# A change to a kernel

A Trainium2 kernel in raw Bass. Each change is traced through the code before it is run; then its result is given, and at the end why.

## The inputs

From the reference program:

~~~python
D_MODEL = 2048
BATCH = 1
SEQ = 256
DEPTH = 1
CHUNK = 64
Q_BLOCK = 128
D_MIX = D_MODEL
HGRN_WIDTH = D_MIX // 2
HGRN_DK = 128
HGRN_HEADS = HGRN_WIDTH // HGRN_DK
HGRN_DV = HGRN_WIDTH // HGRN_HEADS
FOX_WIDTH = D_MIX - HGRN_WIDTH
FOX_HEAD_DIM = 128
FOX_HEADS = FOX_WIDTH // FOX_HEAD_DIM
D_FF = ((8 * D_MODEL // 3 + 255) // 256) * 256
CONV_WIDTH = 3
EPS = 1e-6
FOX_GATE_BIAS_OFFSET = 2.0
IN_SIZES = (HGRN_HEADS * HGRN_DK, HGRN_HEADS * HGRN_DK, HGRN_WIDTH, HGRN_WIDTH,
            FOX_WIDTH, FOX_WIDTH, FOX_WIDTH, FOX_HEADS)
D_IN = sum(IN_SIZES)
DEPTH_2 = 2
N_MEM = 256
N_A_LAYERS = DEPTH_2 // 2
N_B_LAYERS = DEPTH_2 - N_A_LAYERS
HEAD_DIM = 128
MIX_WIDTH = D_MODEL
MEM_HEADS = 4
MEM_WIDTH = MEM_HEADS * HEAD_DIM
BRANCH_WIDTH = MIX_WIDTH - MEM_WIDTH
POOL_WINDOWS = (2, 4, 8, 16)
N_POOL_GROUPS = len(POOL_WINDOWS)
POOL_GROUP = BRANCH_WIDTH // N_POOL_GROUPS
MOBA_HEADS = BRANCH_WIDTH // HEAD_DIM
MOBA_BLOCK = 256
MOBA_TOPK = 3
Q_CHUNK = 64
def setup_inputs(seed=0):
    out = dict(first_inputs(seed))
    for name, value in second_inputs(seed + 1).items():
        if name != "x":
            out[name + "_2"] = value
    return out
def setup_inputs(seed=0):
    import zlib
    import numpy as np
    out = dict(_drawn_inputs(seed))
    spreads = {}
    factors = {'norm1_gain': 2.711,
     'hgrn_norm_gain': 6.517,
     'fox_gate_bias': 3.856,
     'norm2_gain': 4.063,
     'ffn_conv_b': 6.037,
     'final_norm_gain': 2.738,
     'mem_2': 3.74,
     'w_mem_kv_2': 3.602,
     'pool_scale_2': 8.0}
    for name, (base, spread) in spreads.items():
        noise = np.random.default_rng([zlib.crc32(name.encode()), seed]).standard_normal(out[name].shape)
        drawn = base * np.exp(spread * noise) if base else spread * noise
        out[name] = __import__('jax').numpy.asarray(drawn.astype(out[name].dtype))
    for name, factor in factors.items():
        out[name] = (out[name] * factor).astype(out[name].dtype)
    return out
~~~

## The kernel

This version passes the check below. Parts that the changes do not touch are left out, as marked.

~~~python
import concourse.bass as bass
from concourse import mybir
from contextlib import ExitStack
F32 = mybir.dt.float32
F32R = mybir.dt.float32r
BF16 = mybir.dt.bfloat16
U32 = mybir.dt.uint32
ALU = mybir.AluOpType
ACT = mybir.ActivationFunctionType
AX = mybir.AxisListType
P = 128
TOK = 256
TT = TOK // P
D = 2048
KT = D // P
HG = 1024
HH = HG // P
# ... lines 18 to 20 left out
FB = DFF // P
# ... lines 22 to 25 left out
PG = 3
WINDOWS = (2, 4, 8, 16)
PAD = 16
EPS = 1e-6
# ... lines 30 to 33 left out
SLOT = 2048
RAWS = 4
# ... lines 36 to 40 left out
        self.source, self.mats, self.form, self.rhs = source, mats, form, rhs
        self.tile0, self.chunk0 = first
        self.end = (self.tile0 + chunks * tpc, self.chunk0 + chunks)
def program(nc, A):
    ctx = ExitStack()
    with ctx:
        def sb(name, shape, dt=F32):
            return ctx.enter_context(nc.sbuf_tensor(name, shape, dt))
        def sem(name):
            return ctx.enter_context(nc.semaphore(name))
        ident = sb("ident", [P, P])
# ... lines 52 to 54 left out
        rowsel = sb("rowsel", [P, 6])
        headsel = sb("headsel", [P, HH])
        plainsel = sb("plainsel", [P, 2])
# ... lines 58 to 60 left out
        colv = sb("colv", [P, 321])
        convp = sb("convp", [P, FB, 4])
        epsr = sb("epsr", [P, 1])
# ... lines 64 to 66 left out
        lb = sb("lb", [P, HH])
        omlb = sb("omlb", [P, HH])
        lbt = sb("lbt", [P, 4, HH])
# ... lines 70 to 74 left out
        ssq = sb("ssq", [P, TT, 4])
        ssum = sb("ssum", [P, TT])
        nrs = sb("nrs", [P, 4, TT])
        nnm = sb("nnm", [P, TT])
# ... lines 79 to 85 stand in the diff
        K = 1024
        def at(name, kib, shape, dt=F32):
            return nc.alloc_sbuf_tensor_at(name, shape, dt, offset=base + int(kib * K))
        raw = at("raw", 0, [P, RAWS, SLOT])
        hl_ring = at("hl_ring", 32, [P, RINGS, 2, SLOT], F32R)
        hi, lo = hl_ring[:, :, 0, :], hl_ring[:, :, 1, :]
        xt = at("xt", 96, [P, TT, D])
        ahl = at("ahl", 112, [P, KT, 2, TOK], F32R)
# ... lines 94 to 100 stand in the diff
        memh, meml = memhl[:, :, 0, :], memhl[:, :, 1, :]
        normx = at("normx", 80, [P, TT, D])
        rowbuf = at("rowbuf", 176, [P, 2, D])
        ytmp = at("ytmp", 192, [P, 2, 512])
# ... lines 105 to 107 left out
        vrows = at("vrows", 192, [P, 3, P])
# ... lines 109 to 112 left out
        fwhi = at("fwhi", 176, [P, KT, P], F32R)
        fwlo = at("fwlo", 184, [P, KT, P], F32R)
# ... lines 115 to 123 left out
        def blocks(t, n=8):
            return t.rearrange("p (b t) -> p b t", t=TOK)
# ... lines 126 to 130 left out
        G = ctx.enter_context(nc.psum_tensor("G", [P, 4, 512], F32))
        SB = ctx.enter_context(nc.psum_tensor("SB", [P, 2, 512], F32))
        TB = ctx.enter_context(nc.psum_tensor("TB", [P, 512], F32))
        OB = ctx.enter_context(nc.psum_tensor("OB", [P, 512], F32))
        XP = [SB[:, 0, :], SB[:, 1, :], TB[:, :], OB[:, :]]
        memop = nc.dram_tensor("memop_scratch", (P, KT * 2 * TOK), F32R, kind="Internal").ap()
        memkv = nc.dram_tensor("memkv_scratch", (2, P, SLOT), F32, kind="Internal").ap()
        raw_loaded = [sem(f"raw_loaded{s}") for s in range(RAWS)]
        hi_ready, lo_ready, tile_used = sem("hi_ready"), sem("lo_ready"), sem("tile_used")
# ... lines 140 to 153 stand in the diff
        mem_saved, mem_back, row_loaded, res_seq = (sem("mem_saved"), sem("mem_back"), sem("row_loaded"), sem("res_seq"))
        fw_loaded, fb_loaded, fw_hi, fw_lo = sem("fw_loaded"), sem("fb_loaded"), sem("fw_hi"), sem("fw_lo")
        fg_done, fg_seq, fg_act, fw_zero = sem("fg_done"), sem("fg_seq"), sem("fg_act"), sem("fw_zero")
        sel_seq, gate_seq, fg_bias = sem("sel_seq"), sem("gate_seq"), sem("fg_bias")
        f_hi, f_lo, g_silu = sem("f_hi"), sem("f_lo"), sem("g_silu")
# ... lines 159 to 161 left out
        r_sq, r_stat, r_ln, r_rstd, r_seq, r_hi, r_lo = (sem("r_sq"), sem("r_stat"), sem("r_ln"), sem("r_rstd"),
                                                  sem("r_seq"), sem("r_hi"), sem("r_lo"))
        conv_c, conv_1, conv_2, conv_s, h_hi, h_lo = (
            sem("conv_c"), sem("conv_1"), sem("conv_2"), sem("conv_s"), sem("h_hi"), sem("h_lo"))
        s_sc, s_mx, s_exp, s_inv, s_p, s_t, s_tc, s_o, s_tmp = (
            sem("s_scores"), sem("s_max"), sem("s_exp"), sem("s_inv"), sem("s_probs"), sem("s_probsT"),
            sem("s_probsT_sb"), sem("s_out"), sem("s_out_sb"))
# ... lines 169 to 181 left out
        def std(w, col):
            v = kview(w)
            def source(c, t):
                return v[:, t * 8:t * 8 + 8, col + c * 256:col + (c + 1) * 256]
            return source
        def ffn_source(half):
            vg, vu = kview(A["w_ffn_gate"]), kview(A["w_ffn_up"])
            def source(c, t):
                n0 = half * HB * P + (c // 2) * 256
                return (vu if c % 2 else vg)[:, t * 8:t * 8 + 8, n0:n0 + 256]
# ... lines 192 to 194 left out
            def source(c, t):
                k = half * HB + 4 * t
                return v[:, k:k + min(4, HB - 4 * t), c * 512:(c + 1) * 512]
# ... lines 198 to 206 left out
            def source(c, t):
                return v[:, 4 * turn[t]:4 * turn[t] + 4, col + c * 512:col + (c + 1) * 512]
# ... lines 209 to 217 left out
        phases, tiles = {}, []
        at_ = [(0, 0)]
        def add(name, chunks, source, rhs, form="A", tpc=2, size=SLOT, mats=std_mats):
            p = phases[name] = Phase(name, chunks, tpc, size, source, mats, form, rhs, at_[0])
            at_[0] = p.end
            tiles.extend((p, c, t) for c in range(chunks) for t in range(tpc))
        def pairs(hl):
            return lambda k: hl[:, k, :, :]
        def mixed(k):
            return ahl[:, k, :, :] if k < HH else fox_span[:, :, k - HH, :]
        def gathered(k):
            if k >= BB:
# ... lines 230 to 236 stand in the diff
        add("in_fk", 4, std(A["w_in"], 5 * HG), act_ops)
        add("in_fq", 4, std(A["w_in"], 4 * HG), act_ops)
# ... lines 239 to 244 stand in the diff
            add(f"down{half}", 4, down_source(half), h_ops, form="F", tpc=6, size=(SLOT,) * 5 + (SLOT // 2,), mats=down_mats)
        add("mem_k1", 2, std(A["w_mem_kv"][1], 0), act_ops)
        add("in0", 4, std(A["w_in_2"][0], 2 * BR), second_ops)
        add("in0_branch", 6, std(A["w_in_2"][0], 0), second_ops)
# ... lines 249 to 258 left out
        order = list(phases.values())
# ... lines 260 to 271 left out
        def split(eng, act, n):
            if n >= len(tiles):
                return
            size, r, s = tile_size(tiles[n][0], tiles[n][2]), n % RAWS, n % RINGS
            if act:
                eng.wait_ge(raw_loaded[r], (n // RAWS + 1) * 16)
                if n >= RINGS:
                    eng.wait_ge(tile_used, n - RINGS + 1)
                eng.activation(hi[:, s, 0:size], raw[:, r, 0:size], ACT.Copy).then_inc(hi_ready, 1)
            else:
                eng.wait_ge(hi_ready, n + 1)
                eng.tensor_tensor(lo[:, s, 0:size], raw[:, r, 0:size], hi[:, s, 0:size].bitcast(F32),
                                  ALU.subtract).then_inc(lo_ready, 1)
        def cut_phase(eng, act, name, evict, between=None):
            p = phases[name]
            for c in range(p.chunks):
                for t in range(p.tpc):
                    m = c * p.tpc + t
                    split(eng, act, p.tile0 + m + 2)
                    if between is not None:
                        between(m)
# ... lines 293 to 299 stand in the diff
                order = [(mats[b], q) for q in range(len(mats[0][1])) for b in (0, 1)]
# ... lines 301 to 306 stand in the diff
                    eng.matmul(G[:, 2 * pair + b, :], hi[:, s, w], p.rhs(k), start=first and q == 0, stop=False)
                for (b, ks, width, col, first, final), q in order[g:g + 2]:
                    kt, k = ks[q]
                    w = slice(kt * width + col, kt * width + col + P)
# ... lines 311 to 317 stand in the diff
                pair = (p.chunk0 + c) % 2
                for t in range(p.tpc):
# ... lines 320 to 328 left out
                    if t == 0 and p.chunk0 + c >= 2:
                        eng.wait_ge(pair_free[pair], (p.chunk0 + c) // 2)
                    if name.startswith("down") and c == 0:
# ... lines 332 to 338 stand in the diff
                            st, sp = first and q == 0, final and q == len(ks) - 1
                            if p.form == "N":
                                w = slice(kt * width + col, kt * width + col + P)
                                out = G[:, 2 * pair + b // 2, b % 2 * TOK:(b % 2 + 1) * TOK]
                                eng.matmul(out, hi[:, s, w], xhl(k)[:, 0, :], start=st, stop=False)
                                eng.matmul(out, hi[:, s, w], xhl(k)[:, 1, :], start=False, stop=False)
                                last = eng.matmul(out, lo[:, s, w], xhl(k)[:, 0, :], start=False, stop=sp)
# ... lines 346 to 388 left out
        def copy_evict(eng, name, block0, blk=ablk):
# ... lines 390 to 401 left out
        def residual_evict(eng, name, alpha=None, ready=None, stats=False):
            p = phases[name]
            def evict(c):
                chunk_wait(eng, p, c)
                if c == 0 and ready is not None:
                    eng.wait_ge(x_res, ready)
                x = xt[:, :, c * 512:(c + 1) * 512]
                g = 2 * pair_of(p, c)
                if alpha is None:
                    left(eng.tensor_tensor(x, x, G[:, g:g + 2, :], ALU.add), p, c)
                else:
                    left(eng.scalar_tensor_tensor(x, x, alpha, G[:, g:g + 2, :], ALU.mult, ALU.add), p, c)
                if stats:
                    left_wait(eng, p, c)
                    for t in range(TT):
                        eng.bn_stats(lnst[:, t, c, :], x[:, t, :]).then_inc(t_bn, 1)
            return evict
# ... lines 419 to 422 left out
        GAINS = (0, 16, 32, 48)
        HIGHER, LOWER = (ah, ah, o2h, o2h), (al, al, o2l, o2l)
        def squares_evict(eng, name):
            p = phases[name]
            def evict(c):
                left_wait(eng, p, c)
                w = slice(c * 512, (c + 1) * 512)
                for t in range(TT):
                    ins = eng.activation(normx[:, t, w], xt[:, t, w], ACT.Square, accum_out=ssq[:, t, c:c + 1])
# ... lines 432 to 440 stand in the diff
            if u < 3:
# ... lines 442 to 448 stand in the diff
                eng.bn_aggr(lnmv[:, t, :], lnst[:, t, :, :].rearrange("p c s -> p (c s)")).then_inc(t_agg, 1)
            eng.wait_ge(t_agg, first + 2)
        def dve_scale(eng, u):
            if u in (1, 2):
                eng.wait_ge(t_sq, 4 * u)
                eng.tensor_reduce(ssum[:, :], ssq[:, :, :], AX.X, ALU.add).then_inc(t_sum, 1)
# ... lines 455 to 461 stand in the diff
            for t in range(TT):
                if u < 3:
                    ins = eng.tensor_scalar(normx[:, t, :], xt[:, t, :], nrs[:, u, t:t + 1], None, ALU.mult)
                else:
# ... lines 466 to 483 stand in the diff
                    eng.wait_ge(t_y, g + 1)
                    eng.activation(HIGHER[u][:, 2 * g:2 * g + 2, :], blocks(ytmp[:, g % 2, :]), ACT.Copy).then_inc(t_hi, 1)
                    continue
                eng.wait_ge(t_t, 8 * u + g + 1)
                for b in range(2):
                    k = 2 * g + b
                    ins = eng.activation(HIGHER[u][:, k, :], XP[g % 4][:, b * 256:(b + 1) * 256], ACT.Identity,
                                         scale=colv[:, GAINS[u] + k:GAINS[u] + k + 1])
                ins.then_inc(t_hi, 1)
        def dve_turn(eng, u, first):
# ... lines 494 to 533 left out
        FR = 6 * HH
# ... lines 535 to 539 left out
        def pe_heads(eng, H, first=0, end=None):
# ... lines 541 to 580 left out
        def act_heads(eng, H, first=0, end=None):
# ... lines 582 to 601 left out
        def dve_heads(eng, H, first=0, end=None):
# ... lines 603 to 663 left out
        state = [T0[:, 1280 + 384 * b:1664 + 384 * b].rearrange("p (a b) -> p a b", a=3) for b in range(2)]
        QD, KE, GS, OUT = rflat[:, 0, :], rflat[:, 1, :], rflat[:, 3, :], rflat[:, 0, :]
# ... lines 666 to 684 stand in the diff
                q, t = i % 4, i // 4
                sp.dma_start(A["result"][t * P:(t + 1) * P, q * 512:(q + 1) * 512], tok_res(q)[:, t, :]).then_inc(out_stored, 16)
            sp.wait_ge(out_stored, 8 * 16)
        @block.gpsimd
        def _(pool):
            count = [0]
            def link(ins):
# ... lines 692 to 704 stand in the diff
                src = v.rearrange("a (r p) -> (a r) p", p=P)
                pool.dma_start(vrows[r0:r0 + n, tile, :], src).then_inc(vec_loaded, 16)
            link(pool.memset(meanw[:, :], 1.0 / D))
# ... lines 708 to 724 left out
            pool.affine_select(out=rowsel[:, :], in_=rowsel[:, :], compare_op=ALU.is_ge, fill=0.0, base=HH - 1,
                               pattern=[[HH, 6]], channel_multiplier=-1).then_inc(sel_seq, 1)
            for j in range(6):
                pool.dma_start(fbias[j * HH:(j + 1) * HH, :], A["fox_bias"].rearrange("a h -> h a")).then_inc(fb_loaded, 16)
            pool.dma_start(fwraw[:, :, :], A["w_in"][:, 7 * HG:7 * HG + HH].rearrange("(t p) n -> p t n", p=P))\
                .then_inc(fw_loaded, 16)
            pool.wait_ge(vec_t, 1)
            pool.memset(fwhi[:, :, :].bitcast(F32), 0.0).then_inc(fw_zero, 1)
            pool.memset(fwlo[:, :, :].bitcast(F32), 0.0).then_inc(fw_zero, 1)
            def store(l, half):
                pool.dma_start(memkv[l][:, half * 1024:(half + 1) * 1024], stage[:, half * 1024:(half + 1) * 1024])\
# ... lines 736 to 749 stand in the diff
            bring_back(ahl)
            pool.wait_ge(tile_used, phases["down1"].end[0])
            pool.dma_start(rowbuf[:, 0, :], A["final"][0:1, :].broadcast_to([P, D])).then_inc(row_loaded, 16)
            phase_over(pool, "mem_k1")
            store(1, 0)
            pool.wait_ge(stored, 32)
            pool.wait_ge(t_lo, 24)
            pool.dma_start(memA, memkv[0]).then_inc(reloaded, 16)
            pool.wait_ge(tile_used, phases["pool"].end[0])
# ... lines 759 to 766 left out
            pool.wait_ge(stored, 64)
            pool.wait_ge(t_lo, 32)
            pool.dma_start(memB, memkv[1]).then_inc(reloaded, 16)
            pool.wait_ge(s_o, 28)
            for v, row in enumerate(("ln_g", "ln_b")):
                pool.dma_start(lnrow[:, v, :], A[row][1:2, :].broadcast_to([P, D])).then_inc(rows_loaded, 16)
            pool.wait_ge(rows_loaded, 32)
# ... lines 774 to 811 stand in the diff
                pe.matmul(TB[:, :], fwhi[:, k, :], ahl[:, k, :, :], start=k == 0, stop=False)
                last = pe.matmul(TB[:, 0:TOK], fwlo[:, k, :], ah[:, k, :], start=False, stop=k == KT - 1)
            last.then_inc(fg_done, 1)
# ... lines 815 to 876 left out
                    pe_heads(pe, fox, 4 + m, 5 + m)
            pe_phase(pe, "in_fk", between=beside_fk)
# ... lines 879 to 892 stand in the diff
                if m == 0:
                    pe.wait_ge(reloaded, 16)
# ... lines 895 to 897 left out
            pe_phase(pe, "in0_branch", between=beside_branch)
# ... lines 899 to 905 stand in the diff
            pe_phase(pe, "in1")
# ... lines 907 to 922 left out
            pe_phase(pe, "in1_q", between=beside_q)
            pe_phase(pe, "in1_gate", between=beside_gate)
            pe_phase(pe, "out1", halves=(((b_lo, 1),), ((b_lo, 2),), ((b_lo, 3),), ((b_lo, 5),)))
# ... lines 926 to 963 stand in the diff
                    act.activation(rflat[:, 1, :], rflat[:, 1, :], ACT.Sigmoid).then_inc(g_sig, 1)
# ... lines 965 to 967 left out
                if m == 5:
                    act.wait_ge(g_seq, 10)
                    act.activation(T0, B, ACT.Exp).then_inc(g_act, 1)
# ... lines 971 to 1021 left out
            def beside_g(m):
# ... lines 1023 to 1029 left out
                if m == 6:
                    silu_g(2)
                    act.wait_ge(s_tmp, HH)
                    act.activation(fox_hi[:, 4:8, :], ablk[:, 36:40, :], ACT.Copy).then_inc(f_hi, 1)
# ... lines 1034 to 1039 left out
            act.wait_ge(tile_used, phases["in_g"].end[0])
            for b in range(4):
                if b == 2:
# ... lines 1043 to 1050 stand in the diff
                def evict(c):
                    i, n = c // 2, c // 2 + b0
                    if c % 2 == 0:
                        act.wait_ge(gate_sum, n + 1)
                        for b in range(2):
                            f = 2 * n + b
                            act.activation(cbuf[:, b, :], gsum[:, b, :], ACT.Identity, scale=convp[:, f, 2:3],
                                           bias=convp[:, f, 3:4]).then_inc(conv_c, 1)
                    else:
                        act.wait_ge(conv_2, n + 1)
                        act.activation(sbuf_[:, :, :], cbuf[:, :, :], ACT.Silu).then_inc(conv_s, 1)
# ... lines 1062 to 1067 stand in the diff
            act_rstd(act, 2)
            cut_phase(act, True, "mem_k1", no_evict, between=turns(2))
            cut_phase(act, True, "in0", no_evict)
# ... lines 1071 to 1149 left out
        def _(dve):
            counts = {}
            def link(sm, ins):
                key = sm.name
                counts[key] = counts.get(key, 0) + 1
                ins.then_inc(sm, 1)
                dve.wait_ge(sm, counts[key])
            def kv_evict(name):
                p = phases[name]
                def evict(c):
                    chunk_wait(dve, p, c)
                    if name == "mem_k1":
                        dve.wait_ge(stored, 16)
# ... lines 1163 to 1217 stand in the diff
                    dve.wait_ge(g_sig, 1)
                    for h in range(HH):
                        f = head(rflat[:, 1, :], h)
                        ins = dve.tensor_scalar(f, f, omlb[:, h:h + 1], lb[:, h:h + 1], ALU.mult, ALU.add)
                    ins.then_inc(g_seq, 1)
# ... lines 1223 to 1229 stand in the diff
                                               ALU.mult, ALU.add).then_inc(g_seq, 1)
            def beside_i(m):
                if m == 0:
                    dve.wait_ge(fg_done, 1)
                    dve.wait_ge(fb_loaded, 96)
                    dve.tensor_scalar(fx, TB[0:FR, 0:TOK], fbias[0:FR, 0:1], None, ALU.add).then_inc(fg_bias, 1)
                    dve.wait_ge(fg_bias, 1)
                    dve.tensor_tensor(fx, fx, TB[0:FR, TOK:2 * TOK], ALU.add).then_inc(fg_seq, 1)
# ... lines 1238 to 1324 left out
            def beside_g(m):
# ... lines 1326 to 1333 left out
                if m == 7:
                    dve.wait_ge(f_hi, 2)
                    dve.tensor_tensor(fox_lo[:, 4:8, :], ablk[:, 36:40, :], fox_hi[:, 4:8, :].bitcast(F32),
                                      ALU.subtract).then_inc(f_lo, 1)
# ... lines 1338 to 1344 left out
            lower(0)
            gated(3)
# ... lines 1347 to 1354 stand in the diff
                b0 = int(name[-1]) * (HB // 2)
                def evict(c):
                    i, n = c // 2, c // 2 + b0
                    if c % 2 == 0:
# ... lines 1359 to 1366 left out
                        for b in range(2):
                            dve.wait_ge(conv_1, n * 2 + (b + 1))
                            ins = dve.scalar_tensor_tensor(cbuf[:, b, 2:TOK], gsum[:, b, 0:TOK - 2],
                                                           convp[:, 2 * n + b, 0:1],
                                                           cbuf[:, b, 2:TOK], ALU.mult, ALU.add)
                        ins.then_inc(conv_2, 1)
                    else:
# ... lines 1374 to 1378 left out
                        dve.wait_ge(up_mul, n + 1)
                        dve.wait_ge(h_hi, n + 1)
# ... lines 1381 to 1386 stand in the diff
            dve_scale(dve, 2)
            cut_phase(dve, False, "mem_k1", kv_evict("mem_k1"), between=turns(2))
# ... lines 1389 to 1569 left out
~~~

## The check

Each version is built for the chip and then run in the instruction-level simulator with its race detector on. The run must end, and the outputs must be finite and agree with the reference within bounds. A version can fail by a data race, a semaphore race, a deadlock, NaN or inf, wrong values, a read of memory that it has not written, or a refusal by the build. The simulator fills memory that was never written with NaN and refuses most reads of bytes that still belong to an earlier tile.

## Change 1, to the kernel above

~~~diff
--- before.py
+++ after.py
@@ -79,7 +79,6 @@
         lnst = sb("lnst", [P, TT, 4, 6])
         lnmv = sb("lnmv", [P, TT, 2])
         lnrs = sb("lnrs", [P, TT])
-        lnnm = sb("lnnm", [P, TT])
         fwraw = sb("fwraw", [P, KT, HH])
         base = (nc.sbuf_base + 31) // 32 * 32
         ctx.enter_context(nc.sbuf_tensor("fence", [P, 200 * 256], F32))
@@ -94,7 +93,6 @@
         ah, al = ahl[:, :, 0, :], ahl[:, :, 1, :]
         scr = at("scr", 112, [P, 4, SLOT])
         arena = at("arena", 144, [P, 7, SLOT])
-        memtok = at("memtok", 112, [P, TT, D])
         ops2 = at("ops2", 144, [P, KT, 2, TOK], F32R)
         o2h, o2l = ops2[:, :, 0, :], ops2[:, :, 1, :]
         memhl = at("memhl", 144, [P, KT, 2, TOK], F32R)
@@ -140,14 +138,17 @@
         pair_free = [sem("pair_free0"), sem("pair_free1")]
         consts, ident_ready = sem("consts"), sem("ident_ready")
         pool_seq = sem("pool_seq")
-        vec_loaded, x_loaded = sem("vec_loaded"), sem("x_loaded")
-        mem_loaded = [sem(f"mem_loaded{q}") for q in range(4)]
+        vec_loaded = sem("vec_loaded")
+        x_loaded = [sem(f"x_loaded{i}") for i in range(3)]
+        mem_loaded, gain_loaded, gain_t, gain_ready = sem("mem_loaded"), sem("gain_loaded"), sem("gain_t"), sem("gain_ready")
         vec_t, vec_ready = sem("vec_t"), sem("vec_ready")
-        in_t, mem_hi, mem_lo, x_ready = sem("in_t"), sem("mem_hi"), sem("mem_lo"), sem("x_ready")
+        in_t, mem_hi, mem_lo = sem("in_t"), sem("mem_hi"), sem("mem_lo")
+        x_square, x_root, x_rstd, x_sum = sem("x_square"), sem("x_root"), sem("x_rstd"), sem("x_sum")
+        x_scaled, x_rest = sem("x_scaled"), sem("x_rest")
         lb_chain = sem("lb_chain")
         lb_exp = sem("lb_exp")
         stored, reloaded, out_stored = sem("stored"), sem("reloaded"), sem("out_stored")
-        x0_sq, t_sq, t_sum, t_ln, t_rs, t_nm, t_xn = (sem("x0_sq"), sem("t_sq"), sem("t_sum"), sem("t_ln"), sem("t_rs"),
+        t_sq, t_sum, t_ln, t_rs, t_nm, t_xn = (sem("t_sq"), sem("t_sum"), sem("t_ln"), sem("t_rs"),
                                                       sem("t_nm"), sem("t_xn"))
         t_t, t_y, t_hi, t_lo = sem("t_turned"), sem("t_y"), sem("t_hi"), sem("t_lo")
         t_bn, t_agg, x_res = sem("t_bn"), sem("t_agg"), sem("x_res")
@@ -230,7 +231,6 @@
                 return opx[:, k - BB, :, :]
             return opx[:, MH + k, :, :] if k < HH else ops2[:, k, :, :]
         mem_ops, act_ops, h_ops, pool_ops, second_ops = (pairs(memhl), pairs(ahl), pairs(hhl), pairs(phl), pairs(ops2))
-        add("mem_k0", 2, std(A["w_mem_kv"][0], 0), mem_ops)
         add("in_f", 4, std(A["w_in"], HG), act_ops)
         add("in_q", 4, std(A["w_in"], 0), act_ops)
         add("in_i", 2, full_source(A["w_in"], 2 * HG), act_ops, form="F", tpc=4, mats=full_mats)
@@ -239,6 +239,7 @@
         add("in_v", 2, full_source(A["w_in"], 6 * HG), act_ops, form="F", tpc=4, mats=full_mats)
         add("in_g", 4, std(A["w_in"], 3 * HG), act_ops)
         add("out", 4, full_source(A["w_out"], 0, (2, 3, 0, 1)), mixed, form="F", tpc=4, mats=turned_mats)
+        add("mem_k0", 2, std(A["w_mem_kv"][0], 0), mem_ops)
         add("mem_v0", 1, full_source(A["w_mem_kv"][0], 512), mem_ops, form="F", tpc=4, mats=full_mats)
         for half in range(2):
             add(f"ffn{half}", HB, ffn_source(half), act_ops)
@@ -293,7 +294,7 @@
                 evict(c)
         def no_evict(c):
             pass
-        def alternate(eng, p, pair, s, c, t):
+        def alternate(eng, p, pair, s, c, t, hook=None):
             mats = p.mats(c, t)
             last = None
             if len(mats) == 2:
@@ -301,6 +302,8 @@
             else:
                 order = [(mats[0], q) for q in range(len(mats[0][1]))]
             for g in range(0, len(order), 2):
+                if hook is not None:
+                    hook(g // 2)
                 for (b, ks, width, col, first, final), q in order[g:g + 2]:
                     kt, k = ks[q]
                     w = slice(kt * width + col, kt * width + col + P)
@@ -311,7 +314,7 @@
                     last = eng.matmul(G[:, 2 * pair + b, 0:TOK], lo[:, s, w], p.rhs(k)[:, 0, :], start=False,
                                       stop=final and q == len(ks) - 1)
             return last
-        def pe_phase(eng, name, between=None, halves=None):
+        def pe_phase(eng, name, between=None, halves=None, hook=None):
             p = phases[name]
             xhl = p.rhs
             for c in range(p.chunks - (name == "out1")):
@@ -332,7 +335,7 @@
                         eng.wait_ge(h_lo, HB // 2 * int(name[-1]) + min(2 * t + 2, HB // 2))
                     last = None
                     if p.form == "A":
-                        last = alternate(eng, p, pair, s, c, t)
+                        last = alternate(eng, p, pair, s, c, t, hook if m == 0 else None)
                     for b, ks, width, col, first, final in p.mats(c, t) if p.form != "A" else ():
                         bank = 2 * pair + b
                         for q, (kt, k) in enumerate(ks):
@@ -432,9 +435,7 @@
                 ins.then_inc(t_sq, 1)
             return evict
         def act_rstd(eng, u):
-            if u == 0:
-                eng.wait_ge(x0_sq, 2)
-            elif u < 3:
+            if u < 3:
                 eng.wait_ge(t_sum, u)
             else:
                 eng.wait_ge(t_agg, 2)
@@ -442,7 +443,7 @@
                 eng.activation(nrs[:, u, :], ssum[:, :], ACT.Ln, scale=1.0 / D, bias=epsr[:, 0:1]).then_inc(t_ln, 1)
             else:
                 eng.activation(nrs[:, u, :], lnmv[:, :, 1], ACT.Ln, bias=epsl[:, 0:1]).then_inc(t_ln, 1)
-            eng.wait_ge(t_ln, u + 1)
+            eng.wait_ge(t_ln, u)
             eng.activation(nrs[:, u, :], nrs[:, u, :], ACT.Exp, scale=-0.5).then_inc(t_rs, 1)
         def aggregate(eng, first):
             for t in range(TT):
@@ -455,7 +456,7 @@
             if u == 3:
                 eng.wait_ge(t_bn, 8)
                 aggregate(eng, 0)
-            eng.wait_ge(t_rs, u + 1)
+            eng.wait_ge(t_rs, u)
             if u == 3:
                 eng.scalar_tensor_tensor(nnm[:, :], lnmv[:, :, 0], -1.0, nrs[:, 3, :], ALU.mult, ALU.mult).then_inc(t_nm, 1)
                 eng.wait_ge(t_nm, 1)
@@ -466,18 +467,22 @@
                     ins = eng.tensor_scalar(normx[:, t, :], xt[:, t, :], nrs[:, u, t:t + 1], nnm[:, t:t + 1],
                                             ALU.mult, ALU.add)
                 ins.then_inc(t_xn, 1)
+        def pe_turn_group(eng, u, g):
+            if u == 0 and g == 4:
+                eng.wait_ge(x_rest, 1)
+            if u and g == 0:
+                eng.wait_ge(t_xn, 2 * u)
+            if g >= 4:
+                eng.wait_ge(t_y if u == 3 else t_lo, g - 3 if u == 3 else 8 * u + g - 3)
+            for k in range(2):
+                for t in range(TT):
+                    kk = 2 * g + k
+                    last = eng.transpose(XP[g % 4][:, k * 256 + t * P:k * 256 + (t + 1) * P],
+                                         normx[:, t, kk * P:(kk + 1) * P], ident[:, :])
+            last.then_inc(t_t, 1)
         def pe_turn(eng, u, first):
             for g in range(first, first + 4):
-                if g == 0:
-                    eng.wait_ge(t_xn, 2 * (u + 1))
-                if g >= 4:
-                    eng.wait_ge(t_y if u == 3 else t_lo, g - 3 if u == 3 else 8 * u + g - 3)
-                for k in range(2):
-                    for t in range(TT):
-                        kk = 2 * g + k
-                        last = eng.transpose(XP[g % 4][:, k * 256 + t * P:k * 256 + (t + 1) * P],
-                                             normx[:, t, kk * P:(kk + 1) * P], ident[:, :])
-                last.then_inc(t_t, 1)
+                pe_turn_group(eng, u, g)
         def act_turn(eng, u, first):
             for g in range(first, first + 4):
                 if u == 3:
@@ -666,19 +671,11 @@
         block = ctx.enter_context(nc.Block())
         @block.sync
         def _(sp):
-            for q in range(4):
-                for j in range(TT):
-                    sp.dma_start(memtok[:, j, q * 512:(q + 1) * 512],
-                                 A["mem"][j * P:(j + 1) * P, q * 512:(q + 1) * 512]).then_inc(mem_loaded[q], 16)
-            p = phases["mem_k0"]
-            for j in range(1, 4):
-                src = p.source(j // 2, j % 2)
-                dst = raw[:, j, :].rearrange("p (t n) -> p t n", t=src.shape[1])
-                sp.dma_start(dst, src).then_inc(raw_loaded[j], 16)
-                if j == 1:
-                    for t in range(TT):
-                        sp.dma_start(xt[:, t, :], A["x"][t * P:(t + 1) * P, :]).then_inc(x_loaded, 16)
-            for p in order[1:]:
+            sp.dma_start(xt[:, 0, :], A["x"][0:P, :]).then_inc(x_loaded[0], 16)
+            for i in range(2):
+                w = slice(i * 1024, (i + 1) * 1024)
+                sp.dma_start(xt[:, 1, w], A["x"][P:2 * P, w]).then_inc(x_loaded[1 + i], 16)
+            for p in order:
                 sp_phase(sp, p.name)
             for i in range(8):
                 sp.wait_ge(l_out, i + 1)
@@ -692,13 +689,13 @@
                 count[0] += 1
                 ins.then_inc(pool_seq, 1)
                 pool.wait_ge(pool_seq, count[0])
+            link(pool.memset(epsr[:, :], EPS))
             link(pool.memset(ident[:, :], 0.0))
             pool.affine_select(out=ident[:, :], in_=ident[:, :], compare_op=ALU.not_equal, fill=1.0, base=0,
                                pattern=[[-1, P]], channel_multiplier=1).then_inc(ident_ready, 1)
-            link(pool.memset(epsr[:, :], EPS))
             link(pool.memset(epsl[:, :], LN_EPS))
             link(pool.memset(one1[:, :], 1.0))
-            rows = ((A["norm1"], 0, 0, 16), (A["norm2"], 0, 16, 16), (A["final"], 0, 32, 16), (A["ln_g"], 0, 48, 32),
+            rows = ((A["norm2"], 0, 16, 16), (A["final"], 0, 32, 16), (A["ln_g"], 0, 48, 32),
                     (A["ln_b"], 0, 80, 32), (A["pool_scale"], 0, 112, 12), (A["conv_w"][0:2], 1, 0, 88),
                     (A["lbp"], 1, 88, 16), (A["hgain"], 1, 104, 1), (A["conv_w"][2:3], 2, 0, 44), (A["conv_b"], 2, 44, 44))
             for v, tile, r0, n in rows:
@@ -736,14 +733,14 @@
                     .then_inc(stored, 16)
             def bring_back(dst):
                 pool.dma_start(dst[:, :, :, :].rearrange("p k h t -> p (k h t)"), memop).then_inc(mem_back, 16)
+            pool.wait_ge(s_o, HH)
+            for t in range(TT):
+                pool.dma_start(normx[:, t, :], A["mem"][t * P:(t + 1) * P, :]).then_inc(mem_loaded, 16)
             pool.wait_ge(mem_lo, 8)
-            pool.wait_ge(tile_used, 2)
             pool.dma_start(memop, memhl[:, :, :, :].rearrange("p k h t -> p (k h t)")).then_inc(mem_saved, 16)
             phase_over(pool, "mem_k0")
             store(0, 0)
             pool.wait_ge(mem_saved, 16)
-            pool.wait_ge(r_lo, 4)
-            bring_back(memhl)
             left_wait(pool, phases["mem_v0"], 0)
             store(0, 1)
             pool.wait_ge(tile_used, phases["ffn1"].end[0])
@@ -774,38 +771,32 @@
         @block.tensor
         def _(pe):
             pe.wait_ge(ident_ready, 1)
-            for g in range(8):
-                if g % 2 == 0:
-                    pe.wait_ge(mem_loaded[g // 2], 32)
-                if g >= 4:
-                    pe.wait_ge(mem_lo, g - 3)
-                for k in range(2):
-                    for t in range(TT):
-                        kk = 2 * g + k
-                        last = pe.transpose(XP[g % 4][:, k * 256 + t * P:k * 256 + (t + 1) * P],
-                                            memtok[:, t, kk * P:(kk + 1) * P], ident[:, :])
-                last.then_inc(in_t, 1)
+            pe.wait_ge(gain_loaded, 16)
+            pe.transpose(G[:, 3, 0:16], vrows[0:16, 0, :], ident[0:16, 0:16]).then_inc(gain_t, 1)
+            pe.wait_ge(x_scaled, 2)
+            pe_turn(pe, 0, 0)
             def turns(u):
                 def beside(m):
                     if m in (1, 2):
-                        if u == 0 and m == 1:
-                            pe.wait_ge(vec_ready, 1)
                         pe_turn(pe, u, 4 * (m - 1))
                 return beside
             def normed(u):
                 return (((t_lo, 8 * u + 4),), ((t_lo, 8 * u + 8),))
-            first_turns = turns(0)
-            def beside_first(m):
+            def first_tile(k):
+                if k and k % 2 == 0:
+                    pe_turn_group(pe, 0, 3 + k // 2)
+                if k % 2 == 0:
+                    pe.wait_ge(t_lo, k // 2 + 1)
+            def beside_f(m):
                 if m == 0:
+                    pe_turn_group(pe, 0, 7)
+                if m == 1:
                     pe.wait_ge(consts, 1)
-                    pe.wait_ge(mem_lo, 8)
-                    pe.wait_ge(vec_loaded, 11 * 16)
+                    pe.wait_ge(vec_loaded, 10 * 16)
                     for v, n in enumerate((124, 105, 88)):
                         last = pe.transpose(XP[0][:, v * P:v * P + n], vrows[0:n, v, :], ident[0:n, 0:n])
                     last.then_inc(vec_t, 1)
-                first_turns(m)
-            pe_phase(pe, "mem_k0", between=beside_first, halves=(((mem_lo, 4),), ((mem_lo, 8),)))
-            pe_phase(pe, "in_f", halves=normed(0))
+            pe_phase(pe, "in_f", between=beside_f, halves=((), ((t_lo, 8),)), hook=first_tile)
             pe_phase(pe, "in_q")
             pe.wait_ge(fw_lo, 1)
             for k in range(KT):
@@ -879,14 +870,30 @@
             pe_phase(pe, "in_fq", between=beside_fq)
             pe_phase(pe, "in_v", between=beside_v)
             pe_phase(pe, "in_g", between=beside_g)
-            pe_phase(pe, "out", halves=(((f_lo, 1),), ((f_lo, 2),), ((r_lo, 2),), ((r_lo, 4),)))
-            pe.wait_ge(mem_back, 16)
+            def beside_out(m):
+                if m not in (2, 3):
+                    return
+                if m == 2:
+                    pe.wait_ge(s_tmp, HH)
+                    pe.wait_ge(mem_loaded, 32)
+                for g in range(4 * (m - 2), 4 * (m - 2) + 4):
+                    if g >= 4:
+                        pe.wait_ge(mem_lo, g - 3)
+                    for k in range(2):
+                        for t in range(TT):
+                            kk = 2 * g + k
+                            last = pe.transpose(XP[g % 4][:, k * 256 + t * P:k * 256 + (t + 1) * P],
+                                                normx[:, t, kk * P:(kk + 1) * P], ident[:, :])
+                    last.then_inc(in_t, 1)
+            pe_phase(pe, "out", between=beside_out, halves=(((f_lo, 1),), ((f_lo, 2),), ((r_lo, 2),), ((r_lo, 4),)))
+            pe.wait_ge(mem_lo, 8)
+            pe_phase(pe, "mem_k0")
             pe_phase(pe, "mem_v0", between=turns(1))
             pe_phase(pe, "ffn0", halves=normed(1))
             pe_phase(pe, "down0")
             pe_phase(pe, "ffn1")
             pe_phase(pe, "down1")
-            pe.wait_ge(mem_back, 32)
+            pe.wait_ge(mem_back, 16)
             pe_phase(pe, "mem_k1", between=turns(2))
             pe_phase(pe, "in0", halves=normed(2))
             def beside_branch(m):
@@ -899,7 +906,7 @@
             pe_phase(pe, "in0_gate")
             pe_phase(pe, "pool")
             pe_phase(pe, "out0", halves=(((pm_l, 2),), ((pm_l, 3),), ((pm_l, 4),), ((a_lo, 1),)))
-            pe.wait_ge(mem_back, 48)
+            pe.wait_ge(mem_back, 32)
             pe_phase(pe, "mem_v1", between=turns(3))
             pe_phase(pe, "kvs_k", halves=normed(3))
             pe_phase(pe, "kvs_v")
@@ -926,38 +933,41 @@
             pe_last_chunk(pe, "out1")
         @block.scalar
         def _(act):
-            p = phases["mem_k0"]
-            act.dma_start(raw[:, 0, :].rearrange("p (t n) -> p t n", t=8), p.source(0, 0)).then_inc(raw_loaded[0], 16)
-            for g in range(8):
-                act.wait_ge(in_t, g + 1)
-                act.activation(memh[:, 2 * g:2 * g + 2, :], blocks(XP[g % 4]), ACT.Copy).then_inc(mem_hi, 1)
-                if g == 3:
-                    split(act, True, 0)
+            act.dma_start(vrows[0:16, 0, :], A["norm1"].rearrange("a (r p) -> (a r) p", p=P)).then_inc(gain_loaded, 16)
+            act.wait_ge(ident_ready, 1)
+            act.activation(lnrs[:, 0:1], epsr[:, 0:1], ACT.Sqrt)
+            act.wait_ge(x_loaded[0], 16)
+            act.activation(normx[:, 0, :], xt[:, 0, :], ACT.Square, accum_out=ssum[:, 0:1]).then_inc(x_square, 1)
+            act.wait_ge(x_square, 1)
+            act.activation(nrs[:, 0, 0:1], ssum[:, 0:1], ACT.Sqrt, scale=1.0 / D, bias=epsr[:, 0:1]).then_inc(x_root, 1)
+            for i in range(2):
+                w = slice(i * 1024, (i + 1) * 1024)
+                act.wait_ge(x_loaded[1 + i], 16)
+                act.activation(normx[:, 1, w], xt[:, 1, w], ACT.Square, accum_out=ssq[:, 1, i:i + 1]).then_inc(x_square, 1)
+            act.wait_ge(x_sum, 1)
+            act.activation(nrs[:, 0, 1:2], ssum[:, 1:2], ACT.Sqrt, scale=1.0 / D, bias=epsr[:, 0:1]).then_inc(x_root, 1)
+            act.wait_ge(x_rstd, 2)
+            act.activation(normx[:, 1, 1024:2048], xt[:, 1, 1024:2048], ACT.Copy, scale=nrs[:, 0, 1:2]).then_inc(x_rest, 1)
+            split(act, True, 0)
+            act.wait_ge(gain_ready, 1)
+            act_turn(act, 0, 0)
+            act_turn(act, 0, 4)
             split(act, True, 1)
-            act.wait_ge(consts, 1)
-            act.wait_ge(x_loaded, 32)
-            for t in range(TT):
-                act.activation(normx[:, t, :], xt[:, t, :], ACT.Square, accum_out=ssum[:, t:t + 1]).then_inc(x0_sq, 1)
-            act_rstd(act, 0)
             def turns(u):
                 def beside(m):
                     if m in (1, 2):
                         act_turn(act, u, 4 * (m - 1))
                 return beside
-            first_turns = turns(0)
-            def beside_first(m):
-                if m == 1:
-                    act.wait_ge(vec_ready, 1)
-                first_turns(m)
-            cut_phase(act, True, "mem_k0", no_evict, between=beside_first)
-            act.wait_ge(lb_chain, 3)
-            act.activation(lbt[:, 2:4, :], lbt[:, 0:2, :], ACT.Exp).then_inc(lb_exp, 1)
-            act.wait_ge(fw_loaded, 16)
-            act.wait_ge(fw_zero, 2)
-            for j in range(6):
-                ins = act.activation(fwhi[:, :, j * HH:(j + 1) * HH], fwraw[:, :, :], ACT.Copy)
-            ins.then_inc(fw_hi, 1)
-            cut_phase(act, True, "in_f", no_evict)
+            def beside_f(m):
+                if m == 3:
+                    act.wait_ge(lb_chain, 3)
+                    act.activation(lbt[:, 2:4, :], lbt[:, 0:2, :], ACT.Exp).then_inc(lb_exp, 1)
+                    act.wait_ge(fw_loaded, 16)
+                    act.wait_ge(fw_zero, 2)
+                    for j in range(6):
+                        ins = act.activation(fwhi[:, :, j * HH:(j + 1) * HH], fwraw[:, :, :], ACT.Copy)
+                    ins.then_inc(fw_hi, 1)
+            cut_phase(act, True, "in_f", no_evict, between=beside_f)
             def beside_q(m):
                 if m == 0:
                     phase_over(act, "in_f")
@@ -1043,8 +1053,16 @@
                     silu_g(3)
                 act.wait_ge(r_seq, 5 + b)
                 act.activation(ah[:, 2 * b:2 * b + 2, :], ablk[:, 2 * b:2 * b + 2, :], ACT.Copy).then_inc(r_hi, 1)
-            cut_phase(act, True, "out", squares_evict(act, "out"))
+            def beside_out(m):
+                if m in (2, 3):
+                    for g in range(4 * (m - 2), 4 * (m - 2) + 4):
+                        act.wait_ge(in_t, g + 1)
+                        if g == 0:
+                            act.wait_ge(r_lo, 4)
+                        act.activation(memh[:, 2 * g:2 * g + 2, :], blocks(XP[g % 4]), ACT.Copy).then_inc(mem_hi, 1)
+            cut_phase(act, True, "out", squares_evict(act, "out"), between=beside_out)
             act_rstd(act, 1)
+            cut_phase(act, True, "mem_k0", no_evict)
             cut_phase(act, True, "mem_v0", full_evict(act, "mem_v0", mem_values), between=turns(1))
             def ffn_evict(name):
                 b0 = int(name[-1]) * (HB // 2)
@@ -1062,6 +1080,7 @@
                         act.wait_ge(up_mul, n + 1)
                         act.activation(hh[:, 2 * i:2 * i + 2, :], hv[:, :, :], ACT.Copy).then_inc(h_hi, 1)
                 return evict
+            act.wait_ge(mem_saved, 16)
             for half in range(2):
                 cut_phase(act, True, f"ffn{half}", ffn_evict(f"ffn{half}"))
                 cut_phase(act, True, f"down{half}", squares_evict(act, "down1") if half else no_evict)
@@ -1163,55 +1182,59 @@
                     dst = blocks(stage[:, c * 512:(c + 1) * 512])
                     left(fold(dve, dst, pair_of(p, c)), p, c)
                 return evict
-            for g in range(8):
-                dve.wait_ge(mem_hi, g + 1)
-                dve.tensor_tensor(meml[:, 2 * g:2 * g + 2, :], blocks(XP[g % 4]),
-                                  memh[:, 2 * g:2 * g + 2, :].bitcast(F32), ALU.subtract).then_inc(mem_lo, 1)
-                if g == 3:
-                    split(dve, False, 0)
+            dve.wait_ge(gain_t, 1)
+            dve.tensor_copy(colv[:, 0:16], G[:, 3, 0:16]).then_inc(gain_ready, 1)
+            dve.wait_ge(x_root, 1)
+            dve.reciprocal(nrs[:, 0, 0:1], nrs[:, 0, 0:1]).then_inc(x_rstd, 1)
+            dve.wait_ge(x_rstd, 1)
+            dve.tensor_scalar(normx[:, 0, :], xt[:, 0, :], nrs[:, 0, 0:1], None, ALU.mult).then_inc(x_scaled, 1)
+            dve.wait_ge(x_square, 3)
+            dve.tensor_tensor(ssum[:, 1:2], ssq[:, 1, 0:1], ssq[:, 1, 1:2], ALU.add).then_inc(x_sum, 1)
+            dve.wait_ge(x_root, 2)
+            dve.reciprocal(nrs[:, 0, 1:2], nrs[:, 0, 1:2]).then_inc(x_rstd, 1)
+            dve.wait_ge(x_rstd, 2)
+            dve.tensor_scalar(normx[:, 1, 0:1024], xt[:, 1, 0:1024], nrs[:, 0, 1:2], None, ALU.mult).then_inc(x_scaled, 1)
+            split(dve, False, 0)
+            dve.wait_ge(gain_ready, 1)
+            dve_turn(dve, 0, 0)
+            dve_turn(dve, 0, 4)
             split(dve, False, 1)
-            dve.wait_ge(consts, 1)
-            dve_scale(dve, 0)
             def turns(u):
                 def beside(m):
                     if m in (1, 2):
                         dve_turn(dve, u, 4 * (m - 1))
                 return beside
-            first_turns = turns(0)
-            def beside_first(m):
-                if m == 0:
+            def beside_f(m):
+                if m == 1:
+                    dve.wait_ge(consts, 1)
                     dve.wait_ge(vec_t, 1)
-                    dve.tensor_copy(colv[:, 0:124], XP[0][:, 0:124])
+                    dve.tensor_copy(colv[:, 16:124], XP[0][:, 16:124])
                     dve.tensor_copy(colv[:, 124:229], XP[0][:, P:P + 105])
                     dve.tensor_copy(colv[:, 229:317], XP[0][:, 2 * P:2 * P + 88]).then_inc(vec_ready, 1)
                     dve.wait_ge(vec_ready, 1)
-                first_turns(m)
-            cut_phase(dve, False, "mem_k0", kv_evict("mem_k0"), between=beside_first)
-            dve.tensor_copy(convp[:, :, 0:2], colv[:, 124:212].rearrange("p (j b) -> p b j", j=2))
-            dve.tensor_copy(convp[:, :, 2:4], colv[:, 229:317].rearrange("p (j b) -> p b j", j=2))
-            p0, p1 = colv[:, 212:220], colv[:, 220:228]
-            link(lb_chain, dve.tensor_tensor(lbt[:, 2, :], p0, p1, ALU.max))
-            dve.tensor_tensor(lbt[:, 0, :], p0, lbt[:, 2, :], ALU.subtract).then_inc(lb_chain, 1)
-            dve.tensor_tensor(lbt[:, 1, :], p1, lbt[:, 2, :], ALU.subtract).then_inc(lb_chain, 1)
-            counts[lb_chain.name] = 3
-            dve.wait_ge(lb_exp, 1)
-            link(lb_chain, dve.tensor_tensor(lbt[:, 0, :], lbt[:, 2, :], lbt[:, 3, :], ALU.add))
-            link(lb_chain, dve.reciprocal(lbt[:, 1, :], lbt[:, 0, :]))
-            link(lb_chain, dve.tensor_tensor(lb[:, :], lbt[:, 2, :], lbt[:, 1, :], ALU.mult))
-            link(lb_chain, dve.tensor_scalar(omlb[:, :], lb[:, :], -1.0, 1.0, ALU.mult, ALU.add))
-            dve.wait_ge(fw_hi, 1)
-            for j in range(6):
-                w = slice(j * HH, (j + 1) * HH)
-                ins = dve.tensor_tensor(fwlo[:, :, w], fwraw[:, :, :], fwhi[:, :, w].bitcast(F32), ALU.subtract)
-            ins.then_inc(fw_lo, 1)
-            dve.wait_ge(sel_seq, 2)
-            link(gate_seq, dve.tensor_reduce(plainsel[0:FR, :], rowsel[0:FR, :].rearrange("p (a b) -> p a b", a=2), AX.X, ALU.add))
-            link(gate_seq, dve.tensor_scalar(rowsel[0:FR, 3:6], rowsel[0:FR, 3:6], -1.0, None, ALU.mult))
-            dve.tensor_reduce(headsel[0:FR, :], ident[0:FR, 0:FR].rearrange("p (j h) -> p h j", j=6), AX.X, ALU.add)\
-                .then_inc(sel_seq, 1)
-            def beside_f(m):
-                if m == 1:
-                    dve.wait_ge(mem_saved, 16)
+                    dve.tensor_copy(convp[:, :, 0:2], colv[:, 124:212].rearrange("p (j b) -> p b j", j=2))
+                    dve.tensor_copy(convp[:, :, 2:4], colv[:, 229:317].rearrange("p (j b) -> p b j", j=2))
+                    p0, p1 = colv[:, 212:220], colv[:, 220:228]
+                    link(lb_chain, dve.tensor_tensor(lbt[:, 2, :], p0, p1, ALU.max))
+                    dve.tensor_tensor(lbt[:, 0, :], p0, lbt[:, 2, :], ALU.subtract).then_inc(lb_chain, 1)
+                    dve.tensor_tensor(lbt[:, 1, :], p1, lbt[:, 2, :], ALU.subtract).then_inc(lb_chain, 1)
+                    counts[lb_chain.name] = 3
+                if m == 3:
+                    dve.wait_ge(lb_exp, 1)
+                    link(lb_chain, dve.tensor_tensor(lbt[:, 0, :], lbt[:, 2, :], lbt[:, 3, :], ALU.add))
+                    link(lb_chain, dve.reciprocal(lbt[:, 1, :], lbt[:, 0, :]))
+                    link(lb_chain, dve.tensor_tensor(lb[:, :], lbt[:, 2, :], lbt[:, 1, :], ALU.mult))
+                    link(lb_chain, dve.tensor_scalar(omlb[:, :], lb[:, :], -1.0, 1.0, ALU.mult, ALU.add))
+                    dve.wait_ge(fw_hi, 1)
+                    for j in range(6):
+                        w = slice(j * HH, (j + 1) * HH)
+                        ins = dve.tensor_tensor(fwlo[:, :, w], fwraw[:, :, :], fwhi[:, :, w].bitcast(F32), ALU.subtract)
+                    ins.then_inc(fw_lo, 1)
+                    dve.wait_ge(sel_seq, 2)
+                    link(gate_seq, dve.tensor_reduce(plainsel[0:FR, :], rowsel[0:FR, :].rearrange("p (a b) -> p a b", a=2), AX.X, ALU.add))
+                    link(gate_seq, dve.tensor_scalar(rowsel[0:FR, 3:6], rowsel[0:FR, 3:6], -1.0, None, ALU.mult))
+                    dve.tensor_reduce(headsel[0:FR, :], ident[0:FR, 0:FR].rearrange("p (j h) -> p h j", j=6), AX.X, ALU.add)\
+                        .then_inc(sel_seq, 1)
             cut_phase(dve, False, "in_f", copy_evict(dve, "in_f", 8), between=beside_f)
             def beside_q(m):
                 if m == 0:
@@ -1223,7 +1246,6 @@
                 if m == 3:
                     dve.wait_ge(g_act, 1)
                     dve.tensor_scalar(rflat[:, 1, :], rflat[:, 1, :], -1.0, 1.0, ALU.mult, ALU.add).then_inc(g_seq, 1)
-                    dve.wait_ge(stored, 16)
                 if m in (3, 4):
                     for h in range(4 * (m - 3), 4 * (m - 3) + 4):
                         dve.tensor_tensor_scan(head(B, h), scanmask[:, :], head(T0, h), 0.0,
@@ -1347,8 +1369,15 @@
             lower(1)
             lower(2)
             lower(3)
-            cut_phase(dve, False, "out", residual_evict(dve, "out"))
+            def beside_out(m):
+                if m in (2, 3):
+                    for g in range(4 * (m - 2), 4 * (m - 2) + 4):
+                        dve.wait_ge(mem_hi, g + 1)
+                        dve.tensor_tensor(meml[:, 2 * g:2 * g + 2, :], blocks(XP[g % 4]),
+                                          memh[:, 2 * g:2 * g + 2, :].bitcast(F32), ALU.subtract).then_inc(mem_lo, 1)
+            cut_phase(dve, False, "out", residual_evict(dve, "out"), between=beside_out)
             dve_scale(dve, 1)
+            cut_phase(dve, False, "mem_k0", kv_evict("mem_k0"))
             cut_phase(dve, False, "mem_v0", no_evict, between=turns(1))
             def ffn_evict(name):
                 p = phases[name]
@@ -1381,6 +1410,8 @@
                         dve.tensor_tensor(hl[:, 2 * i:2 * i + 2, :], hv[:, :, :], hh[:, 2 * i:2 * i + 2, :].bitcast(F32),
                                           ALU.subtract).then_inc(h_lo, 1)
                 return evict
+            dve.wait_ge(mem_saved, 16)
+            dve.wait_ge(stored, 16)
             for half in range(2):
                 cut_phase(dve, False, f"ffn{half}", ffn_evict(f"ffn{half}"))
                 cut_phase(dve, False, f"down{half}", residual_evict(dve, f"down{half}"))
~~~

### Trace

1. Hunks, in order.
- `lnnm` and `memtok` go.
- Semaphores: `x_loaded` becomes three, `mem_loaded` becomes one; `gain_*`, `x_square`, `x_root`, `x_rstd`, `x_sum`, `x_scaled`, `x_rest` are new; `x0_sq`, `x_ready` go.
- `mem_k0` moves from first phase to after `out`.
- `alternate` and `pe_phase` gain `hook`.
- `act_rstd`, `dve_scale` and the turn waits on `t_ln`, `t_rs`, `t_xn` drop one round; `pe_turn_group` is split out.
- sync loads x in three pieces, then runs `sp_phase` for every phase.
- gpsimd: `epsr` first, norm1 row dropped, mem loaded into `normx` after `s_o`, one `bring_back` removed.
- tensor: gain transpose into `G[:, 3]`, turn 0 partly inside tile 0, mem transposes in `out`, `mem_back` 16 and 32.
- scalar and vector: new norm chain, constants moved to `in_f`, mem split in `out`, waits on `mem_saved` and `stored` before `ffn0`.

2. Gain path. ACT loads `vrows[0:16, 0, :]`; PE waits `gain_loaded` 16 and `ident_ready`, writes `G[:, 3, 0:16]` and increments `gain_t`. DVE copies it to `colv[:, 0:16]` and raises `gain_ready`. Could bank 3 be overwritten early? Its next writer is `in_f` chunk 1. Before that PE waits `x_scaled` 2 and `t_lo`, both raised by DVE after its own `gain_ready` wait or later in its FIFO. ACT waits `gain_ready` before `act_turn`. Closed.

3. `epsr` is written through `link` before `ident_ready`, and ACT waits `ident_ready` before the warm-up `Sqrt`. The read is initialised.

4. Norm chain. ACT squares row tile 0 (`x_square` 1), then writes the root (`x_root` 1). DVE takes the reciprocal (`x_rstd` 1), waits, and overwrites `normx[:, 0, :]`, ordered after the square. ACT squares the halves of tile 1 (`x_square` 2, 3); DVE adds after 3 (`x_sum` 1); ACT takes the root (`x_root` 2); DVE the reciprocal (`x_rstd` 2). DVE then writes `normx[:, 1, 0:1024]` (`x_scaled` 2) and ACT writes 1024:2048 (`x_rest`), waiting `x_rstd` 2. Each count has one raising engine. `ssum` columns 0 and 1 have separate writers. No cycle: DVE's first wait, `gain_t`, needs only PE's first transpose.

5. `ACT.Copy` with `scale=nrs[:, 0, 1:2]`: is the operand legal? The Trainium skill's ScalarE page says ACTIVATE takes scale as an immediate or a `[128,1]` pointer, and the tables page names special operand handling for Copy without refusing this. The other pointer scales printed use `Identity`. A small builder risk stays.

6. Turn 0. Groups 0 to 3 read columns 0:1024, covered by `x_scaled` 2. In tile 0, `order` has 16 entries, so the hook gets 0 to 7. Hook 0 waits `t_lo` 1 for k 0,1. Hook 2 issues group 4 (waits `x_rest`, `t_lo` 1), then waits `t_lo` 2 for k 2,3. Hook 4 issues group 5, waits 3; hook 6 issues group 6, waits 4 for k 6,7. The transposes use SB/TB/OB while accumulation is open in G banks 0 and 1, so no zero region is shared.

7. Group 7 is issued in `beside_f` at m = 0. If `between(m)` ran before the matmuls, group 7 would precede 4 to 6 and `t_t` would mislead ACT. That call is in left-out lines. The tile 1 half waits `t_lo` 8, which needs group 7, and the m = 1 vector transposes reuse XP[0]; both fit a call after the tile. Left as a dependence on unseen lines.

8. Does anything deadlock there? ACT runs `split` 0, then eight groups, then `split` 1. DVE does the same. PE tile 0 needs only split 0 plus `t_lo` 1 to 4; group 7 needs `t_lo` 4; tile 1 needs split 1, which follows `t_lo` 8 on DVE. The chain moves.

9. Vector constants. The row list now has 5 + 3 + 2 = 10 entries, matching `10 * 16`. Rows 0:16 of tile 0 come from the gain load, already awaited. DVE copies `colv[:, 16:124]`. PE's `vec_ready` wait is gone: may PE rewrite XP[0] too soon? DVE waits `vec_ready` at m = 1 before evicting chunk 0, and PE waits `pair_free[0]` at chunk 2. Later SB users follow that.

10. m = 3 of `in_f`: ACT first splits tile 5, needing `tile_used` 3 if RINGS is 3 (32 to 80 KiB). PE tile 2 does not depend on ACT's m = 3. ACT then waits `lb_chain` 3 from DVE m = 1, raises `lb_exp` before waiting `fw_zero`, and the memsets need only `vec_t` from PE m = 1. `fw_lo` is raised by DVE m = 3, before PE needs it after `in_q`. No cycle.

11. `sp_phase` now handles tiles 0 to 3, which the old code loaded by hand. Its body is left out, so whether it guards n < RAWS cannot be read. The load counts of 16 per slot per tile stay right.

12. Mem load. Two DMAs add 32 to `mem_loaded`, and PE waits the full 32. They write `normx`, 80 to 96 KiB, after `s_o` HH. Old users of that range in the head code are left out. `fox_span` cannot be there, because `squares_evict` already wrote `normx` while later `out` chunks read `fox_span`.

13. `squares_evict` in `out` also writes `normx`: does it destroy mem before the transposes? ACT at m = 3 waits `in_t` up to 8, and evict(0) comes after. Closed on the same engine.

14. PE at `out` m = 2 writes XP[0..3]: could the r statistics still be read there? Tile 2 of `out` needs its split, done by ACT and DVE at `out` m = 0, after all of `r_hi` and all of `lower`. PE also waits `s_tmp` HH. Groups 4 to 7 wait `mem_lo` 1 to 4.

15. `memh` and `meml` land at 144 to 176 KiB. ACT waits `r_lo` 4 before group 0, the guard the removed `bring_back(memhl)` used for the same bytes during `out`. DVE follows `mem_hi`. PE waits `mem_lo` 8 before `mem_k0`. That also frees XP for turn 1, whose first four groups have no count of their own.

16. Counts. `t_ln` and `t_rs` get 1 at u = 1 and are awaited at u. `t_xn` gets two per round, awaited at 2u: 2, 4, 6. `t_sq` 4 comes from `out`, 8 from `down1`. Printed `bring_back(ahl)` makes `mem_back` 16 for `mem_k1`; 32 for `mem_v1` is the old 48 less one. Moving a two-chunk phase keeps pair parity.

17. The save DMA reads `memhl` after `mem_lo` 8. The ffn evictions may reuse it: ACT and DVE both wait `mem_saved` 16, and DVE waits `stored` 16 for stage half 0. Pool reaches both from `mem_k0` finishing, independent of ffn. ACT's `cbuf` write follows `gate_sum` from DVE. Half 1 had no ffn wait before either, and its timing relative to ffn is unchanged.

18. `dve_scale(dve, 1)` before `mem_k0` waits `t_sq` 4 and `t_rs` 1; ACT reaches `act_rstd` 1 before its own `mem_k0`. PE's first `mem_k0` tiles were split during `out`. No cycle.

19. Weighing: no fault follows from printed lines. The riskiest new access is the mem DMA into `normx`, reread by PE and then overwritten by ACT. The last part closes on `act.wait_ge(in_t, g + 1)`, the first on `pool.wait_ge(s_o, HH)` only as far as unseen tenants allow. The remaining doubts are a race on that range, `sp_phase` for tiles 0 to 3, and the Copy scale. The forecast is a pass.

Verdict before the run: it passes the check (chance of passing: 80 in 100).

### Result

The version failed with a semaphore race.

~~~text
SemaphoreRace: Pool (I-891) increments semaphore 133:stored from 16 to 32 and is not ordered after DVE (I-14581)'s wait for it >= 16, which can be met by Pool (I-888) (incremented it to 16) and also by this update: on hardware the wait may pass after either.
~~~

## Trying a fix

The message names two Pool increments of `stored` and one DVE wait for 16. I-888 is `store(0, 0)`, taking it to 16; I-891 is `store(0, 1)`, taking it to 32. Before the change DVE waited in `beside_q`, long before `mem_v0`. The change moved that wait to the line before the `ffn` loop. DVE has no evict in `mem_v0`, so ACT can empty the chunk and Pool can pass `left_wait` and issue `store(0, 1)` before DVE waits. Pool waits only for `mem_saved` in between, which says nothing of the first store's completion. Thus increments of the second DMA can fill the count of 16. `kv_evict` also waits for 16 on `stored` in `mem_k1`. A repair can order the second store after the first one's completion; one Pool wait covers both DVE waits.

~~~diff
--- before.py
+++ after.py
@@ -742,4 +742,5 @@
             store(0, 0)
             pool.wait_ge(mem_saved, 16)
+            pool.wait_ge(stored, 16)
             left_wait(pool, phases["mem_v0"], 0)
             store(0, 1)
~~~

With the wait, every increment of `store(0, 1)` follows all sixteen of `store(0, 0)`, so neither DVE wait for 16 can be met by the wrong DMA. No count changes, and no cycle arises, since Pool waits on a DMA it has already issued. The later waits for 32 and 64 keep their old order, likely helped by left-out lines. The remaining risk is a hidden second fault: the tenants of `normx`, the unseen `sp_phase`, or stage half 1 beside `ffn0`. Chance of passing: 80 in 100.

The patched version passed the check.

The run confirms that the race on `stored` is gone and shows no second fault; the patched version was not run on a chip. The patch cures the fault and gives up any overlap of the two stores. "Pool waits only for `mem_saved` in between" is false: `left_wait(pool, phases["mem_v0"], 0)` stands there too. The forecast's word on the waits for 32 and 64 guessed at left-out lines. A semaphore per store would also serve.

## Why change 1 failed

The deciding rule: an increment that a wait did not count is safe when it is ordered after that wait, or after the increments that the wait counted. The Trainium skill's DMA page gives the reason: two DMAs in flight on one semaphore can fill the count together before the first has landed. Before the change the first form held, through the wait in `beside_q` at m == 3, many phases before `mem_v0`.

A chip could thus release DVE while the first store still reads `stage`. Harm follows if DVE's next writes touch those bytes; how likely that is was not run.

The trace in hindsight. Step 17 went wrong. It treated "DVE waits `stored` 16 for stage half 0" as enough and did not ask which increments could meet that wait. Its remark that half 1's timing relative to ffn is unchanged missed that half 1's store raises the same semaphore.

Two hunks showed the fault: one deletes `dve.wait_ge(stored, 16)` from `beside_q`, the other adds it after DVE's `mem_v0`. Step 1 listed the new wait but not the deletion, and no step compared the old and new places against `store(0, 1)`. Step 16 recounted `t_ln`, `t_xn` and `mem_back` but left `stored` out. Step 19's "no fault follows from printed lines" is false, since the two hunks and Pool's lines are printed; it ranked the `normx` load as the riskiest access and passed over this one.

To carry over. When a wait on a DMA semaphore, or a DMA that raises it, moves in a kernel, list every DMA that raises that semaphore, and check that each one that the wait does not count is issued only after the counted ones have completed or the waiter has passed; a count that can be reached is not enough.
